# A change to a kernel

A Trainium2 kernel in Tile. Each change is traced through the code before it is run; then its result is given, and at the end why.

## The inputs

From the reference program:

~~~python
D_MODEL = 1024
BATCH = 1
SEQ = 1024
DEPTH = 1
GRID_W = 64
CTX_LEN = 256
EPS = 1e-6
SSD_HEADS = 16
SSD_HEAD_DIM = 64
SSD_INNER = SSD_HEADS * SSD_HEAD_DIM
SSD_GROUPS = 2
SSD_HPG = SSD_HEADS // SSD_GROUPS
SSD_STATE = 128
SSD_CONV = 3
SSD_CHUNK = 128
BC_WIDTH = SSD_GROUPS * SSD_STATE
XBC_WIDTH = SSD_INNER + 2 * BC_WIDTH
DA_HEADS = 4
DA_QK_DIM = 64
DA_V_DIM = 2 * DA_QK_DIM
DA_INNER = DA_HEADS * DA_V_DIM
Q_BLOCK = 128
ROPE_BASE = 10000.0
ROPE_AXIS_DIM = DA_QK_DIM // 2
MIX_WIDTH = SSD_INNER + DA_INNER
SPLITS = (SSD_INNER,
          SSD_INNER + XBC_WIDTH,
          SSD_INNER + XBC_WIDTH + 2 * SSD_HEADS,
          SSD_INNER + XBC_WIDTH + 2 * SSD_HEADS + DA_INNER,
          SSD_INNER + XBC_WIDTH + 2 * SSD_HEADS + 2 * DA_INNER)
IN_WIDTH = SPLITS[-1] + DA_INNER
D_FF = 2816
FFN_CONV = 3
kernel_name = 'hybrid_ssd_diffattn_dit_block'
F32 = jnp.float32
_first_inputs = setup_inputs
~~~

The reference program's inputs, by name, type and shape:

~~~text
x: float32 [1, 1024, 1024]
c: float32 [1, 1024]
ctx: float32 [1, 256, 1024]
c_ctx: float32 [1024]
w_mod: float32 [1, 1024, 6144]
b_mod: float32 [1, 6144]
norm1_g: float32 [1, 1024]
w_in: float32 [1, 1024, 4128]
conv_w: float32 [1, 3, 1536]
conv_b: float32 [1, 1536]
a_log: float32 [1, 2, 16]
dt_bias: float32 [1, 2, 16]
d_skip: float32 [1, 2, 16]
ssd_norm_g: float32 [1, 1024]
lam_q1: float32 [1, 64]
lam_k1: float32 [1, 64]
lam_q2: float32 [1, 64]
lam_k2: float32 [1, 64]
subln_g: float32 [1, 128]
w_out: float32 [1, 1536, 1024]
norm2_g: float32 [1, 1024]
w_up: float32 [1, 1024, 5632]
ffn_conv_w: float32 [1, 3, 2816]
ffn_conv_b: float32 [1, 2816]
w_down: float32 [1, 2816, 1024]
final_g: float32 [1024]
~~~

## The kernel

This version passes the check below. Parts that the changes do not touch are left out, as marked.

~~~python
import math
from contextlib import ExitStack
import numpy as np
import concourse.bass as bass
import concourse.tile as tile
from concourse import mybir
F32 = mybir.dt.float32
F32R = mybir.dt.float32r
AF = mybir.ActivationFunctionType
ALU = mybir.AluOpType
AX = mybir.AxisListType
PSUM = bass.MemoryType.PSUM
DRAM = bass.MemoryType.DRAM
P = 128
D = 1024
KT = D // P
SEQ = 1024
CTX = 256
TOK = SEQ + CTX
NT = TOK // P
CT = CTX // P
NL = SEQ // P
NH = 16
HD = 64
INNER = 1024
NG = 2
NS = 128
DA_H = 4
QK = 64
VD = 128
FF = 2816
NJ = FF // P
EPS = 1e-6
LAM_INIT = 0.8 - 0.6 * math.exp(-0.3 * 0)
GRID_W = 64
A_FILL = 0.9
# ... lines 37 to 44 stand in the diff
G_BUFS = 3
HB_BUFS = 2
Z_BUFS = 2
T_BUFS = 2
S_COST = 3.4
M_COST = 1.2
G_LONG = 3.3
G_A = 1.1
G_B = 2.3
N_EARLY = 2
E_B22 = "gvgv"
E_S1 = "vvvv"
E_T1 = "vvvv"
E_S3 = "vvvv"
E_S2 = "vvvv"
E_T2 = "vvvv"
E_T3 = "vvvv"
E_S4 = "gvgg"
# ... lines 63 to 71 left out
def r32(ap):
    return ap.bitcast(F32)
class Prog:
    def __init__(self, tc, io, dbg=None):
        self.tc, self.nc, self.io, self.dbg = tc, tc.nc, io, dbg or {}
        self.pin = False
    def pool(self, es, name, bufs=1, side="left", space=None):
        kw = dict(name=name, bufs=bufs, reuse_waits="tile")
        if space is not None:
            kw["space"] = space
        if space is None:
            kw["side"] = side
        if space is DRAM:
            kw.pop("reuse_waits")
        return es.enter_context(self.tc.tile_pool(**kw))
    def stat_pool(self, es, name, bufs):
        p = self.pool(es, name, bufs, space=PSUM)
        return lambda n: p.tile([P, 512], F32, tag="st", name=n)
    def split(self, hi, lo, src, lo_eng=None):
        nc = self.nc
        nc.scalar.copy(hi, src)
        (lo_eng or nc.vector).tensor_tensor(out=lo, in0=src, in1=hi, op=ALU.subtract)
    def load_w(self, src, kt=KT, w=P, gain=None):
        nc, wp = self.nc, self.wp
        raw = wp.tile([P, kt, w], F32, tag="raw", bufs=self.w_raw, name="w_raw")
        hi = wp.tile([P, kt, w], F32R, tag="hi", bufs=self.w_split, name="w_hi")
        lo = wp.tile([P, kt, w], F32R, tag="lo", bufs=self.w_split, name="w_lo")
        nc.sync.dma_start(raw, src)
        if gain is not None:
            nc.gpsimd.tensor_tensor(out=raw, in0=raw, in1=gain.unsqueeze(2).broadcast_to([P, kt, w]), op=ALU.mult)
        self.split(hi, lo, raw, nc.gpsimd)
        return hi, lo
    def pe(self, ins):
        if self.pin:
            self.tc.keep_in_program_order(ins)
        return ins
    def mm(self, out, lhsT, rhs, start=True, stop=True):
        self.pe(self.nc.tensor.matmul(out, lhsT=lhsT, rhs=rhs, start=start, stop=stop))
    def mm3(self, out, lhs, rhs, first, last):
        self.mm(out, lhs[0], rhs[0], first, False)
        self.mm(out, lhs[1], rhs[0], False, False)
        self.mm(out, lhs[0], rhs[1], False, last)
    def dense(self, out, w, xhi, xlo, t0, n):
        kt = w[0].shape[1]
        for k in range(kt):
            self.mm3(out, (w[0][:, k, :], w[1][:, k, :]),
                     (xhi[:, k, t0:t0 + n], xlo[:, k, t0:t0 + n]), k == 0, k == kt - 1)
    def col_sums(self, sp, pp, src):
        *_, part = self.col_sum_steps(sp, pp, src, len(src))
        return part
    def col_sum_steps(self, sp, pp, src, n):
        nc = self.nc
        for i, s in enumerate(src):
# ... lines 125 to 127 left out
            yield
            if i == 0:
                ps = pp("cs_ps")
            j = i % 4
            self.pe(nc.tensor.matmul(ps[32 * j:32 * j + 32, :m], lhsT=self.ones[:, :32], rhs=sq[:, :m], start=i < 4,
                                     stop=i >= n - 4, tile_position=(0, 32 * j)))
        part = sp.tile([P, 512], F32, name="part", bufs=1)
        nc.scalar.copy(part[:, :m], ps[:, :m])
        yield part[:, :m]
    def col_rstd(self, sp, pp, part, n_feat, s0=None):
        nc = self.nc
        nb = part.shape[-1] // P
        ps = pp("cr_ps")
        rhs = self.inv32[:, 0:2] if s0 is None else self.gsel
        w = 2 if s0 is None else 4
        for b in range(nb):
            self.mm(ps[:, b * w:b * w + w], part[:, b * P:(b + 1) * P], rhs)
        rs = sp.tile([P, 4, w], F32, name="rcol", bufs=2)
        rs = rs[:, :nb, :]
        ms = ps[:, :nb * w].rearrange("p (b w) -> p b w", w=w)
        if s0 is None:
            nc.scalar.activation(rs, ms, AF.Sqrt, bias=self.eps[:, 0:1], scale=1.0 / n_feat)
        else:
            nc.vector.tensor_tensor(out=rs, in0=s0, in1=s0, op=ALU.mult)
            nc.vector.tensor_scalar_mul(rs, rs, n_feat * EPS)
            nc.vector.tensor_tensor(out=rs, in0=ms, in1=rs, op=ALU.add)
            nc.scalar.activation(rs, rs, AF.Sqrt, scale=1.0 / n_feat)
        nc.vector.reciprocal(out=rs, in_=rs)
        return rs
    def bcast_cols(self, sp, pp, rs, h):
        nc = self.nc
        dg = sp.tile([P, 4, P], F32, name="dg", bufs=self.dg_bufs)
        nb = rs.shape[1]
        for b in range(nb):
            nc.vector.tensor_scalar_mul(dg[:, b, :], self.ident, rs[:, b, h:h + 1])
        ps = pp("bc_ps")
        ps = ps[:, :nb * P]
        self.mm(ps, self.ones, dg[:, :nb, :].rearrange("p b t -> p (b t)"))
        return ps
    def rstd_steps(self, sp, pp, src, n, n_feat, out=None):
        for part in self.col_sum_steps(sp, pp, src, n):
            yield
        rs = self.col_rstd(sp, pp, part, n_feat)
        yield
        bc = self.bcast_cols(sp, pp, rs, 0)
        if out is None:
            out = sp.tile([P, 512], F32, name="rs", bufs=2)
        out = out[:, :bc.shape[-1]]
        self.nc.scalar.copy(out, bc)
        yield out
    def token_rstd(self, sp, pp, src, n_feat):
        *_, out = self.rstd_steps(sp, pp, src, len(src), n_feat)
        return out
    def build(self):
        with ExitStack() as es:
# ... lines 183 to 191 stand in the diff
            self.pin, self.rest = True, False
            at = self.attention(att)
            z = self.zproj(hw)
            self.run(at, z, A_FILL, False)
            hw.close()
            sd = self.ssd(ssd)
            self.run(at, sd, B_FILL, True)
            self.pin = False
            att.close()
            e_pa.close()
            def ssd_rest():
                self.rest = True
                for _ in sd:
                    pass
                ssd.close()
            with ExitStack() as e:
                self.mixffn(e, ssd_rest, e_pm)
    def run(self, at, filler, fill, drain):
        debt = 0.0
        for tile_no, gap in at:
            debt += fill * gap
            while debt > 0:
                cost = next(filler, None)
                if cost is None:
# ... lines 216 to 219 left out
    def consts(self, es):
        nc, io = self.nc, self.io
        cp = self.cp = self.pool(es, "cp")
        self.dp = self.pool(es, "dp", space=DRAM)
        self.w_raw, self.w_split = 2, 3
        self.sq_bufs = self.dg_bufs = 2
        def ld(name, shape, src=None, eng=None):
            t = cp.tile(shape, F32, name="c_" + name)
            (eng or nc.gpsimd).dma_start(t, io[name] if src is None else src)
            return t
        self.cc = cp.tile([P, KT, 2], F32, name="cc")
        nc.scalar.dma_start(self.cc[:, :, 0], io["c_col"])
        nc.scalar.dma_start(self.cc[:, :, 1], io["cctx_col"])
        self.masks = ld("masks", [P, 3, P], eng=nc.scalar)
        self.ident, self.tri_f, self.tri_b = (self.masks[:, i, :] for i in range(3))
# ... lines 235 to 237 left out
        nc.vector.tensor_reduce(out=self.gsel, in_=self.ident.rearrange("p (g r) -> p g r", r=32), axis=AX.X, op=ALU.add)
# ... lines 239 to 243 left out
        self.bmod = ld("bmod", [P, 48])
        self.g1 = ld("g1", [P, KT])
# ... lines 246 to 253 left out
        bc = lambda n: io[n].broadcast_to([P, 32])
        self.alog = ld("alog", [P, 32], bc("alog"))
        self.dtb = ld("dtb", [P, 32], bc("dtb"))
        self.dsk = ld("dskp", [P, 2, NH], io["dskp"].broadcast_to([P, 2, NH]))
        lamv = self.lamv = cp.tile([P, 4, QK], F32, name="lamv")
        for i, n in enumerate(("lq1", "lk1", "lq2", "lk2")):
            nc.gpsimd.dma_start(lamv[:, i, :], io[n].broadcast_to([P, QK]))
        self.sc = cp.tile([P, KT, 2], F32, name="sc")
        nc.scalar.activation(self.sc, self.cc, AF.Silu)
        self.s0 = cp.tile([P, NL, DA_H], F32, name="s0")
        self.modc = cp.tile([P, 2, 16], F32, name="modc")
        self.modl = cp.tile([P, 32], F32, name="modl")
        self.amod = cp.tile([P, 2, KT], F32, name="amod")
        self.vd = self.dp.tile([DA_H, 2, P, NT, VD], F32R, name="vd")
        self.qd = self.dp.tile([2, 4, 2, 2, 32, SEQ], F32R, name="qd")
        self.kd = self.dp.tile([2, 4, 2, 2, 32, TOK], F32R, name="kd")
        self.xtok = self.dp.tile([NT, P, INNER], F32, name="xtok")
        self.btok = self.dp.tile([NT, P, NG * NS], F32, name="btok")
        self.bt = self.dp.tile([NG, P, SEQ], F32, name="bt")
        self.ct = self.dp.tile([NG, P, SEQ], F32, name="ct")
        self.zt = self.dp.tile([KT, P, SEQ], F32, name="zt")
        self.gd = self.dp.tile([NL, NG, P, 8, P], F32, name="gd")
        self.hbd = self.dp.tile([NT, P, INNER], F32, name="hbd")
        self.yd = self.dp.tile([KT, P, SEQ], F32, name="yd")
        self.od = self.dp.tile([DA_H, P, SEQ], F32, name="od")
        self.x1d = self.dp.tile([KT, P, SEQ], F32, name="x1d")
        self.gf_d = self.dp.tile([NJ, P, SEQ], F32, name="gf_d")
        self.atd = self.dp.tile([2, P, P], F32, name="atd")
    def consts_late(self):
        nc, cp = self.nc, self.cp
        for t in (self.convw, self.convb, self.gs):
            nc.vector.tensor_scalar_mul(t, t, 0.5)
        self.aneg = cp.tile([P, 32], F32, name="aneg")
        nc.scalar.activation(self.aneg, self.alog, AF.Exp)
        nc.vector.tensor_scalar_mul(self.aneg, self.aneg, -1.0)
        self.dsum = self.dsk[:, 0, :]
        nc.vector.tensor_add(self.dsum, self.dsum, self.dsk[:, 1, :])
        self.subg8 = cp.tile([P, 1], F32, name="subg8")
        nc.vector.tensor_scalar_mul(self.subg8, self.subg, 1.0 - LAM_INIT)
        lj = cp.tile([P, 2, QK], F32, name="lj")
        ls = cp.tile([P, 2], F32, name="ls")
        for i in range(2):
            nc.vector.tensor_tensor(out=lj[:, i, :], in0=self.lamv[:, 2 * i, :], in1=self.lamv[:, 2 * i + 1, :], op=ALU.mult)
        nc.vector.tensor_reduce(out=ls, in_=lj, axis=AX.X, op=ALU.add)
        nc.scalar.activation(ls, ls, AF.Exp)
        self.nlam = cp.tile([P, 1], F32, name="nlam")
        nc.vector.tensor_sub(self.nlam, ls[:, 1:2], ls[:, 0:1])
        nc.vector.tensor_scalar_add(self.nlam, self.nlam, -LAM_INIT)
    def startup(self, es):
        nc, io = self.nc, self.io
        self.hlp = self.pool(es, "hl", side="right")
        hl = self.hl = [self.hlp.tile([P, KT, SEQ], F32R, name=f"hl{i}") for i in range(2)]
        self.hc_es = ExitStack()
# ... lines 307 to 383 stand in the diff
        raw = self.vwp.tile([P, KT, 272], F32, name="vraw", bufs=1)
        w = [self.vwp.tile([P, KT, 272], F32R, name=f"vw{i}", bufs=2) for i in range(2)]
        nc.sync.dma_start(raw, self.io["wV"][half])
        self.split(w[0], w[1], raw, nc.gpsimd)
        self.vws.append(w)
        return w
# ... lines 390 to 396 stand in the diff
    def decay_prep(self, gp, c, g):
        nc = self.nc
        i, r0 = c + CT, c * NH + g * 8
        R = gp.tile([P, 2, 8, P], F32, name="R", bufs=2)
        for d in range(2):
            nc.sync.dma_start(R[:, d], self.atd[d][r0:r0 + 8].unsqueeze(0).broadcast_to([P, 8, P]))
            a_s = self.acum[:, d, i, g * 8:g * 8 + 8].unsqueeze(2).broadcast_to([P, 8, P])
            nc.gpsimd.tensor_tensor(out=R[:, d], in0=R[:, d], in1=a_s, op=ALU.add)
        nc.vector.tensor_tensor(out=R[:, 0], in0=R[:, 0], in1=R[:, 1], op=ALU.max)
        nc.scalar.activation(R[:, 0], R[:, 0], AF.Exp, scale=-1.0)
        for o, d, tri in ((1, 0, self.tri_f), (0, 1, self.tri_b)):
            for h in range(8):
                dt = self.dtt[:, d, i, g * 8 + h:g * 8 + h + 1]
                nc.vector.scalar_tensor_tensor(out=R[:, o, h, :], in0=R[:, 0, h, :], scalar=dt, in1=tri,
# ... lines 411 to 423 stand in the diff
                if ctx:
                    pc = pp.tile([P, 512], F32, tag="sm", name="pc")
                    self.dense(pc[:, :CTX], w, *hc, 0, CTX)
                for t in range(2):
                    self.dense(pl[:, t * 512:(t + 1) * 512], w, *hl, t * 512, 512)
# ... lines 429 to 461 stand in the diff
            prep = iter([(c, g) for c in range(NL) for g in range(NG)])
            gp = self.pool(e, "gpp")
            with ExitStack() as e2:
                rp = self.pool(e2, "rp", 2)
                cs = rp.tile([P, 2, SEQ], F32, bufs=1, name="cs")
                nc.sync.dma_start(cs, io["rope"])
                for pair in range(2):
                    for u0, ctx, dst in ((U_K, True, self.kd), (U_Q, False, self.qd)):
                        (ca, la), (cb, lb) = unit(u0 + 2 * pair, ctx), unit(u0 + 2 * pair + 1, ctx)
                        def put(ab, r, t0, n):
                            hi = rp.tile([P, 512], F32R, name="rhi", bufs=3)
                            lo = rp.tile([P, 512], F32R, name="rlo", bufs=3)
                            if ctx:
                                self.split(hi[:, :n], lo[:, :n], r)
                            else:
                                nc.scalar.mul(hi[:, :n], r, QK ** -0.5)
                                nc.vector.scalar_tensor_tensor(out=lo[:, :n], in0=r, scalar=QK ** -0.5, in1=hi[:, :n],
                                                               op0=ALU.mult, op1=ALU.subtract)
                            for s, t in ((0, hi), (1, lo)):
                                nc.sync.dma_start(r32(dst[pair, :, s, ab, :, t0:t0 + n]), r32(t[:, :n]))
                        if ctx:
                            put(0, ca[:, :CTX], 0, CTX)
                            put(1, cb[:, :CTX], 0, CTX)
                        base = CTX if ctx else 0
                        for t in range(2):
                            sl = slice(t * 512, (t + 1) * 512)
                            cos, sin = cs[:, 0, sl], cs[:, 1, sl]
                            tm = [rp.tile([P, 512], F32, name=f"tm{i}") for i in range(4)]
                            for o, a, c in ((0, la, cos), (1, lb, sin), (2, lb, cos), (3, la, sin)):
                                nc.vector.tensor_tensor(out=tm[o], in0=a[:, sl], in1=c, op=ALU.mult)
                            nc.gpsimd.tensor_tensor(out=tm[0], in0=tm[0], in1=tm[1], op=ALU.subtract)
                            nc.gpsimd.tensor_tensor(out=tm[2], in0=tm[2], in1=tm[3], op=ALU.add)
                            put(0, tm[0], base + t * 512, 512)
                            put(1, tm[2], base + t * 512, 512)
                        if pair == 0 and ctx:
                            self.dt_prep(pp)
                        else:
                            for _ in range(4):
                                self.decay_prep(gp, *next(prep))
            for a in prep:
                self.decay_prep(gp, *a)
            with ExitStack() as e2:
                cvp = self.pool(e2, "cv", 2)
                def to_tok(u, y):
                    st = cvp.tile([P, NT, P], F32, name="st")
                    for i0 in range(0, NT, 4):
                        n = min(4, NT - i0)
                        pt = pp.tile([P, 4, P], F32, tag="tr", name="ptr")
                        for i in range(n):
                            nc.tensor.transpose(pt[:, i, :], y[:, (i0 + i) * P:(i0 + i + 1) * P], self.ident)
                        nc.any.tensor_copy(out=st[:, i0:i0 + n, :], in_=pt[:, :n, :])
# ... lines 513 to 516 left out
                    nc.sync.dma_start(dst.rearrange("t p f -> p t f"), st)
                prev = None
                for u in range(12):
                    ctx = u < U_C
                    pc, pl = unit(u, ctx)
                    if prev:
                        to_tok(*prev)
                    y = cvp.tile([P, TOK], F32, bufs=4, name="y")
                    prev = (u, y) if ctx else None
                    for ps, o, n in ((pc, 0, CTX), (pl, CTX, SEQ)):
                        if ps is None:
                            continue
                        ys = y[:, o:o + n]
                        nc.scalar.activation(ys, ps[:, :n], AF.Identity, bias=self.convb[:, u:u + 1],
                                             scale=self.convw[:, 1, u:u + 1])
                        nc.vector.scalar_tensor_tensor(out=ys[:, 1:], in0=ps[:, 0:n - 1], scalar=self.convw[:, 0, u:u + 1],
                                                       in1=ys[:, 1:], op0=ALU.mult, op1=ALU.add)
                        nc.vector.scalar_tensor_tensor(out=ys[:, :n - 1], in0=ps[:, 1:n], scalar=self.convw[:, 2, u:u + 1],
                                                       in1=ys[:, :n - 1], op0=ALU.mult, op1=ALU.add)
                        th = cvp.tile([P, SEQ], F32, name="th")
                        nc.scalar.activation(th[:, :n], ys, AF.Tanh)
                        nc.vector.scalar_tensor_tensor(out=ys, in0=th[:, :n], scalar=1.0, in1=ys, op0=ALU.add, op1=ALU.mult)
# ... lines 539 to 544 stand in the diff
        self.ea = self.acum
        nc.scalar.activation(self.ea, self.acum, AF.Exp)
        nc.vector.tensor_add(self.modl, self.modl, self.bmod[:, 16:48])
        self.gate2, self.shift3, self.gate5 = self.modl[:, 0:8], self.modl[:, 8:16], self.modl[:, 24:32]
        self.a2 = cp.tile([P, KT], F32, name="a2")
        nc.vector.scalar_tensor_tensor(out=self.a2, in0=self.modl[:, 16:24], scalar=1.0, in1=self.g2,
                                       op0=ALU.add, op1=ALU.mult)
    def dt_prep(self, pp):
        nc, cp = self.nc, self.cp
        dt = self.dtt
        SH = [P, 2, NT, NH]
        bias = self.dtb.rearrange("p (d h) -> p d h", d=2).unsqueeze(2).broadcast_to(SH)
        an = self.aneg.rearrange("p (d h) -> p d h", d=2).unsqueeze(2).broadcast_to(SH)
        with ExitStack() as e:
            tp = self.pool(e, "dtp")
            t = [tp.tile(SH, F32, name=f"dt{i}") for i in range(4)]
            v = nc.vector
            v.tensor_tensor(out=dt, in0=dt, in1=bias, op=ALU.add)
# ... lines 563 to 567 left out
            v.tensor_tensor(out=t[1], in0=t[0], in1=t[1], op=ALU.mult)
            v.tensor_tensor(out=t[2], in0=t[1], in1=t[1], op=ALU.mult)
            v.tensor_scalar_mul(t[3], t[2], 1.0 / 17)
            for c in (15, 13, 11, 9, 7, 5, 3):
                v.scalar_tensor_tensor(out=t[3], in0=t[3], scalar=1.0 / c, in1=t[2], op0=ALU.add, op1=ALU.mult)
            v.scalar_tensor_tensor(out=t[3], in0=t[3], scalar=1.0, in1=t[1], op0=ALU.add, op1=ALU.mult)
            v.tensor_scalar_max(dt, dt, 0.0)
            v.scalar_tensor_tensor(out=dt, in0=t[3], scalar=2.0, in1=dt, op0=ALU.mult, op1=ALU.add)
            self.acum = cp.tile(SH, F32, name="acum")
            da, acum, atot = t[0], self.acum, t[2]
            v.tensor_tensor(out=da, in0=dt, in1=an, op=ALU.mult)
            self.dte = cp.tile(SH, F32, name="dte")
            self.cd = cp.tile(SH, F32, name="cd")
            for d, tri in ((0, self.tri_f), (1, self.tri_b)):
                for lhs, o in ((tri, acum), (self.ones, atot)):
                    ps = pp.tile([P, 512], F32, tag="tr", name="psd")
                    nc.tensor.matmul(ps[:, :160], lhsT=lhs, rhs=da[:, d].rearrange("p t h -> p (t h)"), start=True, stop=True)
                    v.tensor_copy(o[:, d].rearrange("p t h -> p (t h)"), ps[:, :160])
                ps = pp.tile([P, 512], F32, tag="tr", name="psa")
                nc.tensor.matmul(ps[:, :P], lhsT=da[:, d, CT:, :].rearrange("p t h -> p (t h)"), rhs=tri, start=True, stop=True)
# ... lines 588 to 592 left out
            v.tensor_tensor(out=self.dte, in0=self.dte, in1=dt, op=ALU.mult)
            nc.scalar.activation(self.cd, atot, AF.Exp)
    def zproj(self, es):
        nc = self.nc
        zp = self.pool(es, "zp", 2, side="right")
        for u in range(KT):
            w = self.load_w(self.io["wU"][U_Z + u])
            for t in range(2):
                p = self.pm.tile([P, 512], F32, tag="mm", name="pz")
                sl = slice(t * 512, (t + 1) * 512)
                for k in range(KT):
                    self.mm3(p, (w[0][:, k, :], w[1][:, k, :]), (self.hl[0][:, k, sl], self.hl[1][:, k, sl]),
                             k == 0, k == KT - 1)
                    if k < KT - 1:
                        yield 0.65
                zo = zp.tile([P, 512], F32, name="zo")
                nc.scalar.activation(zo, p, AF.Tanh, scale=0.5)
                nc.vector.scalar_tensor_tensor(out=zo, in0=zo, scalar=1.0, in1=p, op0=ALU.add, op1=ALU.mult)
                nc.sync.dma_start(self.zt[u][:, sl], zo)
                yield 0.65
    def attention(self, es):
        nc = self.nc
        ap = self.pool(es, "ap", 2)
        heads = {}
        def load_head(h):
            pair, hh = divmod(h, 2)
            S, K = [], []
            for c in range(2):
                hc = 2 * hh + c
                s = ap.tile([P, SEQ], F32R, name="S")
                nc.sync.dma_start(r32(s), r32(self.qd[pair, hc].rearrange("a b r t -> (a b r) t")))
                k2 = []
                for part in range(2):
                    kt = ap.tile([P, TOK], F32R, name=f"K{part}")
                    for dup in range(2):
                        nc.sync.dma_start(r32(kt[dup * 64:(dup + 1) * 64, :]),
                                          r32(self.kd[pair, hc, part].rearrange("b r t -> (b r) t")))
                    k2.append(kt)
                S.append(s), K.append(k2)
            v = []
            for s in range(1 if h >= F32_FROM else 2):
                vt = ap.tile([P, NT, VD], F32R, name=f"V{s}")
                nc.sync.dma_start(r32(vt), r32(self.vd[h, s]))
                v.append(vt)
            return S, K, v
        def scores(n, c, st):
            h, qt = divmod(n, NL)
            S, K, _ = heads[h]
            sc = self.pa.tile([P, TOK], F32, tag="sc", name="sc", bufs=1)
            for o, w in ((0, 512), (512, 512), (1024, 256)):
                for i in range(2):
                    self.mm(sc[:, o:o + w], S[c][:, qt * P:(qt + 1) * P], K[c][i][:, o:o + w], i == 0, i == 1)
            et = ap.tile([P, TOK], F32, name="et", bufs=3)
            acc = self.s0[:, qt, h:h + 1] if c == 0 else st[:, 4:5]
            nc.vector.tensor_reduce(out=st[:, c:c + 1], in_=sc, axis=AX.X, op=ALU.max, negate=True)
            nc.scalar.activation(et, sc, AF.Exp, bias=st[:, c:c + 1], accum_out=acc)
            return et
        def weigh(n, st, ex):
            h, qt = divmod(n, NL)
            nc.vector.reciprocal(out=st[:, 5:6], in_=st[:, 4:5])
            nc.vector.scalar_tensor_tensor(out=st[:, 6:7], in0=st[:, 5:6], scalar=self.nlam[:, 0:1],
                                           in1=self.s0[:, qt, h:h + 1], op0=ALU.mult, op1=ALU.mult)
            nc.vector.scalar_tensor_tensor(out=ex[0], in0=ex[1], scalar=st[:, 6:7], in1=ex[0], op0=ALU.mult, op1=ALU.add)
            return ex[0]
        def transpose(n, w, wt, gi):
            m = 4 if gi < 2 else 2
            tr = self.pa.tile([P, 4, P], F32, tag="tr", name="tr")
            for i in range(m):
                kt = gi * 4 + i
                self.pe(nc.tensor.transpose(tr[:, i, :], w[:, kt * P:(kt + 1) * P], self.ident))
            qi = n % 2
            hi, lo = (t[:, :m, qi * P:(qi + 1) * P] for t in wt[gi])
            if n // NL >= F32_FROM:
                (nc.scalar.copy if WT_ENG[gi] == "a" else nc.vector.tensor_copy)(r32(hi), tr[:, :m, :])
            else:
                self.split(hi, lo, tr[:, :m, :])
        def values(n, wt):
            h, qt = divmod(n, NL)
            v = heads[h][2]
            po = self.pa.tile([P, 512], F32, tag="tr", name="po")
            for kt in range(NT):
                g, i = divmod(kt, 4)
                if h >= F32_FROM:
                    self.mm(po[:, :256], r32(v[0][:, kt, :]), r32(wt[g][0][:, i, :]), kt == 0, kt == NT - 1)
                    continue
                self.mm3(po[:, :256], (v[0][:, kt, :], v[1][:, kt, :]), (wt[g][0][:, i, :], wt[g][1][:, i, :]),
                         kt == 0, kt == NT - 1)
            oo = ap.tile([P, 256], F32, name="oo")
            nc.scalar.copy(oo, po[:, :256])
            nc.sync.dma_start(self.od[h][:, (qt - 1) * P:(qt + 1) * P], oo)
        n_all = DA_H * NL
        wt, done, prev = None, None, None
        for n in range(n_all + 2):
            if n < n_all:
                if n % NL == 0:
                    heads[n // NL] = load_head(n // NL)
                if n == 0:
                    yield n, FIRST_GAP
                st = ap.tile([P, 8], F32, name="stat", bufs=4)
                e0 = scores(n, 0, st)
            if done is not None:
# ... lines 694 to 696 left out
            else:
                long = True
                yield n, G_LONG if n < n_all else 2.0
            if prev is not None:
                m, pst, pex = prev
                w = weigh(m, pst, pex)
            if n < n_all:
                e1 = scores(n, 1, st)
            if prev is not None:
                if m % 2 == 0:
                    wt = [[ap.tile([P, 4, 256], F32R, name=f"wt{s}", bufs=4) for s in range(2)] for _ in range(3)]
                for gi in range(2):
                    transpose(m, w, wt, gi)
                yield n, G_A if long else G_B
                transpose(m, w, wt, 2)
                if m % 2 == 1:
                    done = (m, wt)
                yield n, G_A if long else G_B
            prev = (n, st, [e0, e1]) if n < n_all else None
    def ssd(self, es):
        nc = self.nc
        sp = self.pool(es, "sp", 2, side="right")
        def bc_h(t, d, i):
            return t[:, d, i, :].unsqueeze(2).broadcast_to([P, NH, HD])
# ... lines 721 to 728 left out
        def state_prep(d, i, xt):
            xw = sp.tile([P, INNER], F32, name="xw")
            nc.gpsimd.tensor_tensor(out=h3(xw), in0=h3(xt), in1=bc_h(self.dte, d, i), op=ALU.mult)
            return xw
        def state(d, i, prev, xw, bt):
            hn = sp.tile([P, INNER], F32, name="H0" if d == 0 else "hb", bufs=2 if d == 0 else HB_BUFS)
            if prev is not None:
                nc.gpsimd.tensor_tensor(out=h3(hn), in0=h3(prev), in1=bc_h(self.cd, d, i), op=ALU.mult)
            for g in range(NG):
                sl = slice(g * 512, (g + 1) * 512)
                s = self.pm.tile([P, 512], F32, tag="mm", name="s")
                self.mm(s, bt[:, g * NS:(g + 1) * NS], xw[:, sl])
                if prev is None:
                    nc.vector.tensor_copy(hn[:, sl], s)
                else:
                    nc.vector.tensor_tensor(out=hn[:, sl], in0=hn[:, sl], in1=s, op=ALU.add)
            return hn
        def bwd(i):
            xt, bt = load_tok(i)
            xw = state_prep(1, i, xt)
            def go():
# ... lines 750 to 752 left out
                yield S_COST
            return go
        def fwd(i, tok):
            xt, bt = tok or load_tok(i)
            xw = state_prep(0, i, xt)
            def go():
                self.Hf = state(0, i, self.Hf, xw, bt)
                yield S_COST
            return go
        chunk = {}
        def main(c, g):
            i, cs, ks = c + CT, slice(c * P, (c + 1) * P), slice(4 * g, 4 * g + 4)
# ... lines 765 to 776 left out
            nc.sync.dma_start(zc, self.zt[ks, :, cs].rearrange("k p t -> p k t"))
            G = sp.tile([P, 8, P], F32, name="G", bufs=G_BUFS)
            nc.sync.dma_start(G, self.gd[c, g])
            def go():
                xg = slice(g * 512, (g + 1) * 512)
                e = [{"p": nc.gpsimd, "d": nc.vector}[x] for x in (ENG_R if self.rest else ENG_B)]
                if g == 0:
                    ps = self.pm.tile([P, NG, P], F32, tag="mm", name="scs")
                    for gg in range(NG):
                        self.mm(ps[:, gg, :], bl[:, gg, :], cl[:, gg, :])
                    sc = sp.tile([P, NG, P], F32, name="sc")
                    nc.scalar.copy(sc, ps)
                    chunk[c, "s"] = sc
                    yield M_COST * 0.44
                nc.vector.tensor_tensor(out=G, in0=G, in1=chunk[c, "s"][:, g, :].unsqueeze(1).broadcast_to([P, 8, P]),
                                        op=ALU.mult)
                ts = []
                for d, st in ((0, self.Hf), (1, hb)):
                    po = self.pm.tile([P, 512], F32, tag="mm", name="yo")
                    self.mm(po, cl[:, g, :], st[:, xg])
                    t = sp.tile([P, 8, HD], F32, name=f"t{d}", bufs=T_BUFS)
                    if e[d] is nc.gpsimd:
                        nc.scalar.copy(t.rearrange("p h d -> p (h d)"), po)
                    src = t if e[d] is nc.gpsimd else h3(po)
                    e[d].tensor_tensor(out=t, in0=src, in1=self.ea[:, d, i, 8 * g:8 * g + 8].unsqueeze(2)
                                       .broadcast_to([P, 8, HD]), op=ALU.mult)
# ... lines 803 to 819 left out
        def finish():
            yg, zc, ks, cs, e = late.pop(0)
            pt = self.pm.tile([P, 4, P], F32, tag="mm", name="yt")
# ... lines 823 to 832 left out
        late = []
# ... lines 834 to 850 left out
    def mixffn(self, es, ssd_rest, e_pm):
        nc, io = self.nc, self.io
# ... lines 853 to 856 left out
        self.wp, self.w_split = self.pool(e_o, "wo"), 2
        p2 = self.stat_pool(e_p2, "mop", 3)
# ... lines 859 to 893 left out
        sp = self.pool(e_mx, "mx", 2, side="right")
# ... lines 895 to 912 left out
        st = bank = lambda name: pu.tile([P, 512], F32, tag="b", name=name)
        tpool = [self.pool(es, "tp0", 4)]
        wp = self.pool(es, "wu")
# ... lines 916 to 922 left out
        def parts(src, lo_eng=None):
            kt = src.shape[1]
            hi, lo = (wp.tile([P, 4, P], F32R, name=n, bufs=3)[:, :kt, :] for n in ("whi", "wlo"))
# ... lines 926 to 933 left out
        def mix(t, ysr, each, half=lambda: None):
            ys, rs = ysr
            for dt in range(KT):
                raw = raw_w(io["wO"][dt][:, 0:8, :])
                p = bank("pb")
                for c in range(2):
                    ks = slice(4 * c, 4 * c + 4)
# ... lines 941 to 963 left out
        def each1(dt):
# ... lines 965 to 967 left out
            rs = step(n2[0])
# ... lines 969 to 976 left out
        class Unit:
# ... lines 978 to 996 left out
            def p2(u, keep=False):
# ... lines 998 to 1001 left out
            def add(u, name, in0, in1):
# ... lines 1003 to 1050 left out
        rs = step(n2[1])
# ... lines 1052 to 1115 left out
        xs = [[], []]
# ... lines 1117 to 1122 left out
        for t in range(2):
# ... lines 1124 to 1131 left out
            for dt in range(KT):
# ... lines 1133 to 1136 left out
                for b in range(nblk):
# ... lines 1138 to 1143 left out
                    if t and dt == 0 and b < 3:
                        rs = step(fn[0])
# ... lines 1146 to 1215 left out
def kernel(**inputs):
# ... lines 1217 to 1220 left out
    io = {n: nc.dram_tensor(n, a.shape, mybir.dt.from_np(a.dtype), kind="ExternalInput").ap() for n, a in arrays.items()}
    io["outT"] = nc.dram_tensor("outT", (KT, P, SEQ), F32, kind="ExternalOutput").ap()
# ... lines 1223 to 1227 left out
~~~

## The check

Each version is built for the chip and then run in the instruction-level simulator with its race detector on. The run must end, and the outputs must be finite and agree with the reference within bounds. A version can fail by a data race, a semaphore race, a deadlock, NaN or inf, wrong values, a read of memory that it has not written, or a refusal by the build. The simulator fills memory that was never written with NaN and refuses most reads of bytes that still belong to an earlier tile. Tile gives a tile its slot at its first write; tiles of one tag take their slots in the order in which the code first writes them, while other ready work may be reordered; a deadlock over slots is found when the kernel is built.

## Change 1, to the kernel above

~~~diff
--- before.py
+++ after.py
@@ -37,8 +37,11 @@
 ENG_B = "ppppdp"
 ENG_R = "pdppdp"
 LAG = 1
+M_RATE = 2, 1
 WM_BUFS = 4
-N_PRE = 4
+N_PRE = 5
+LATE0 = 6
+LATE_N = 4
 F32_FROM = 2
 WT_ENG = "aad"
 AHEAD = 1
@@ -183,9 +186,8 @@
             self.consts(es)
             hw, att, ssd = ExitStack(), ExitStack(), ExitStack()
             self.startup(hw)
-            self.wp = self.pool(hw, "wp", side="right")
             with ExitStack() as e:
-                self.inproj(e)
+                self.inproj(e, hw)
             e_pm, e_pa = ExitStack(), ExitStack()
             self.pm = self.pool(e_pm, "pm", 3, space=PSUM)
             self.pa = self.pool(e_pa, "pa", 2, space=PSUM)
@@ -307,77 +309,92 @@
         hcp = self.pool(self.hc_es, "hc")
         hc = self.hc = [hcp.tile([P, KT, CTX], F32R, name=f"hc{i}") for i in range(2)]
         self.vw_es, self.vps_es = ExitStack(), ExitStack()
-        self.vps = self.pool(self.vps_es, "vps", 4, space=PSUM)
+        self.vps = self.pool(self.vps_es, "vps", 5, space=PSUM)
         self.vwp, self.vws = self.pool(self.vw_es, "vwp"), []
-        with ExitStack() as e:
-            sp = self.pool(e, "st", 2, side="right")
-            pp = self.pool(e, "stp", 1, space=PSUM)
-            p2 = self.stat_pool(e, "stq", 2)
-            xc = sp.tile([P, KT, CTX], F32, bufs=1, name="xc")
-            nc.sync.dma_start(xc, io["ctxT"])
-            xl = sp.tile([P, KT, SEQ], F32, bufs=1, name="xl")
-            for t in range(2):
-                for k in range(0, KT, 4):
-                    sl = (slice(None), slice(k, k + 4), slice(t * 512, (t + 1) * 512))
-                    nc.sync.dma_start(xl[sl], io["xT"][sl])
-            parts = ((1, xc, hc, 0, CTX), (0, xl, hl, 0, 512), (0, xl, hl, 512, 512))
-            def mod_mm(g):
-                pm = pp.tile([P, 256], F32, name="pm")
-                nc.vector.memset(pm, 0.0)
-                for k in range(KT):
-                    wm = sp.tile([P, D], F32, bufs=WM_BUFS, name="wm")
-                    nc.sync.dma_start(wm, io["wmA"][g, k])
-                    for j in range(4):
-                        nc.tensor.matmul(pm[32 * j:32 * j + 2, :], lhsT=self.sc[:, k, :],
-                                         rhs=wm[:, j * 256:(j + 1) * 256], start=k == 0, stop=k == KT - 1,
-                                         tile_position=(0, 32 * j))
-                return pm
-            def mod(g, pm):
-                msb = sp.tile([P, 256], F32, bufs=1, name="msb")
-                nc.vector.tensor_copy(msb, pm)
-                pt = pp.tile([P, 2, P], F32, name="pt")
-                for b in range(2):
-                    nc.tensor.transpose(pt[:, b, :], msb[:, b * P:(b + 1) * P], self.ident)
-                for v in range(2):
-                    pick = lambda t: t.rearrange("p (s g q b) -> p s g q b", s=2, g=2, q=2)[:, :, g]
-                    for s in range(2):
-                        nc.vector.tensor_tensor(
-                            out=pick(self.modc[:, v, :])[:, s],
-                            in0=pt.rearrange("p b (s q r) -> p s q b r", s=2, q=2)[:, s, :, :, v],
-                            in1=pick(self.bmod[:, 0:16])[:, s], op=ALU.add)
-                    ks = slice(4 * g, 4 * g + 4)
-                    nc.vector.scalar_tensor_tensor(out=self.amod[:, v, ks], in0=self.modc[:, v, 8 + 4 * g:12 + 4 * g],
-                                                   scalar=1.0, in1=self.g1[:, ks], op0=ALU.add, op1=ALU.mult)
-            def normed(x, t0, n):
-                rs = self.token_rstd(sp, p2, [x[:, k, t0:t0 + n] for k in range(KT)], D)
-                for k in range(KT):
-                    xs = x[:, k, t0:t0 + n]
-                    (nc.gpsimd if k % 3 == 2 else nc.vector).tensor_tensor(out=xs, in0=xs, in1=rs, op=ALU.mult)
-            def modulated(g):
-                for v, x, (hi, lo), t0, n in parts:
-                    for k in range(4 * g, 4 * g + 4):
-                        xa = x[:, k, t0:t0 + n]
-                        nc.vector.tensor_scalar(out=xa, in0=xa, scalar1=self.amod[:, v, k:k + 1],
-                                                scalar2=self.modc[:, v, k:k + 1], op0=ALU.mult, op1=ALU.add)
-                        self.split(hi[:, k, t0:t0 + n], lo[:, k, t0:t0 + n], xa, nc.gpsimd if k % 2 else nc.vector)
-            for v, x, h, t0, n in parts:
-                normed(x, t0, n)
-            pm = mod_mm(0)
-            w = self.load_v(0)
-            mod(0, pm)
-            modulated(0)
-            pm = mod_mm(1)
-            self.pvs = [self.vps.tile([P, 512], F32, name="pv") for _ in range(N_PRE)]
-            for i in range(N_PRE):
-                self.v_part(i, w, 0)
-            mod(1, pm)
-            modulated(1)
-        self.consts_late()
-    def v_part(self, i, w, k0):
+        self.st_es, wm_es = ExitStack(), ExitStack()
+        sp = self.pool(self.st_es, "st", 2, side="right")
+        p2 = self.stat_pool(self.st_es, "stq", 2)
+        xl = sp.tile([P, KT, SEQ], F32, bufs=1, name="xl")
+        mp = self.pool(wm_es, "wm", side="right")
+        pp = self.pool(wm_es, "stp", 1, space=PSUM)
+        xc = mp.tile([P, KT, CTX], F32, name="xc")
+        nc.sync.dma_start(xc, io["ctxT"])
+        def load_x(t):
+            for k in range(0, KT, 4):
+                sl = (slice(None), slice(k, k + 4), slice(t * 512, (t + 1) * 512))
+                nc.sync.dma_start(xl[sl], io["xT"][sl])
+        parts = ((1, xc, hc, 0, CTX), (0, xl, hl, 0, 512), (0, xl, hl, 512, 512))
+        srcs = [[x[:, k, t0:t0 + n] for k in range(KT)] for v, x, h, t0, n in parts]
+        load_x(0)
+        def mod_mm(g):
+            pm = pp.tile([P, 256], F32, tag="m", name="pm")
+            nc.vector.memset(pm, 0.0)
+            for k in range(KT):
+                wm = mp.tile([P, D], F32, bufs=WM_BUFS, name="wm")
+                self.wm_load = nc.sync.dma_start(wm, io["wmA"][g, k])
+                for j in range(4):
+                    nc.tensor.matmul(pm[32 * j:32 * j + 2, :], lhsT=self.sc[:, k, :],
+                                     rhs=wm[:, j * 256:(j + 1) * 256], start=k == 0, stop=k == KT - 1,
+                                     tile_position=(0, 32 * j))
+            return pm
+        def mod(g, pm):
+            msb = mp.tile([P, 256], F32, name="msb")
+            nc.vector.tensor_copy(msb, pm)
+            pt = pp.tile([P, 2, P], F32, tag="m", name="pt")
+            for b in range(2):
+                nc.tensor.transpose(pt[:, b, :], msb[:, b * P:(b + 1) * P], self.ident)
+            for v in range(2):
+                pick = lambda t: t.rearrange("p (s g q b) -> p s g q b", s=2, g=2, q=2)[:, :, g]
+                for s in range(2):
+                    nc.vector.tensor_tensor(
+                        out=pick(self.modc[:, v, :])[:, s],
+                        in0=pt.rearrange("p b (s q r) -> p s q b r", s=2, q=2)[:, s, :, :, v],
+                        in1=pick(self.bmod[:, 0:16])[:, s], op=ALU.add)
+                ks = slice(4 * g, 4 * g + 4)
+                nc.vector.scalar_tensor_tensor(out=self.amod[:, v, ks], in0=self.modc[:, v, 8 + 4 * g:12 + 4 * g],
+                                               scalar=1.0, in1=self.g1[:, ks], op0=ALU.add, op1=ALU.mult)
+        def scaled(i, rs):
+            for k, xs in enumerate(srcs[i]):
+                (nc.gpsimd if k % 3 == 2 else nc.vector).tensor_tensor(out=xs, in0=xs, in1=rs, op=ALU.mult)
+        def modulated(g, i):
+            v, x, (hi, lo), t0, n = parts[i]
+            for k in range(4 * g, 4 * g + 4):
+                xa = x[:, k, t0:t0 + n]
+                nc.vector.tensor_scalar(out=xa, in0=xa, scalar1=self.amod[:, v, k:k + 1],
+                                        scalar2=self.modc[:, v, k:k + 1], op0=ALU.mult, op1=ALU.add)
+                self.split(hi[:, k, t0:t0 + n], lo[:, k, t0:t0 + n], xa, nc.gpsimd if k % 2 else nc.vector)
+        def late():
+            for rs in self.rstd_steps(sp, p2, srcs[2], KT, D):
+                yield
+            scaled(2, rs)
+            modulated(0, 2)
+            yield
+            modulated(1, 2)
+            yield
+        for i in range(2):
+            scaled(i, self.token_rstd(sp, p2, srcs[i], D))
+        pm = mod_mm(0)
+        w = self.load_v(0)
+        mod(0, pm)
+        modulated(0, 0)
+        modulated(0, 1)
+        pm = mod_mm(1)
+        with self.tc.issue_after(self.wm_load.ins):
+            self.load_v(1)
+            load_x(1)
+        self.pvs = {(0, i): self.vps.tile([P, 512], F32, name="pv") for i in range(N_PRE)}
+        for i in range(N_PRE):
+            self.v_part(0, i, 0)
+        mod(1, pm)
+        modulated(1, 0)
+        modulated(1, 1)
+        wm_es.close()
+        self.late = late()
+    def v_part(self, half, i, k0):
         h = self.hc if i < CT else self.hl
-        t0 = (i if i < CT else i - CT) * P
+        w, t0 = self.vws[half], (i if i < CT else i - CT) * P
         for k in range(k0, k0 + 4):
-            self.mm3(self.pvs[i][:, :272], (h[0][:, k, t0:t0 + P], h[1][:, k, t0:t0 + P]),
+            self.mm3(self.pvs[half, i][:, :272], (h[0][:, k, t0:t0 + P], h[1][:, k, t0:t0 + P]),
                      (w[0][:, k, :], w[1][:, k, :]), k == 0, k == KT - 1)
     def load_v(self, half):
         nc = self.nc
@@ -390,7 +407,7 @@
     def mod_rest(self, mp, scb, c):
         nc = self.nc
         wt = mp.tile([P, D], F32, bufs=2, name="wt")
-        nc.sync.dma_start(wt, self.io["wmB"][c])
+        self.wm_load = nc.sync.dma_start(wt, self.io["wmB"][c])
         jk = mp.tile([P, D], F32, bufs=1, name="jk")
         nc.vector.scalar_tensor_tensor(out=jk, in0=wt, scalar=1.0, in1=scb, op0=ALU.mult, op1=ALU.mult,
                                        accum_out=self.modl[:, c:c + 1])
@@ -411,13 +428,17 @@
                                                op0=ALU.mult, op1=ALU.mult)
         nc.gpsimd.tensor_tensor(out=R[:, 0], in0=R[:, 0], in1=R[:, 1], op=ALU.add)
         nc.sync.dma_start(self.gd[c, g], R[:, 0])
-    def inproj(self, es):
+    def inproj(self, es, e_wp):
         nc, io, dp = self.nc, self.io, self.dp
         hl, hc = self.hl, self.hc
         es.callback(self.hc_es.close)
-        with ExitStack() as e:
+        with ExitStack() as e, ExitStack() as e_mp:
             mod_i = iter(range(32))
+            def mods(n):
+                for _, c in zip(range(n), mod_i):
+                    self.mod_rest(mp, scb, c)
             def unit(u, ctx=True):
+                mods(M_RATE[1])
                 w = self.load_w(io["wU"][u])
                 pl = pp.tile([P, SEQ], F32, tag="lat", name="lat")
                 pc = None
@@ -429,33 +450,39 @@
                 return pc, pl
             dtt = self.dtt = self.cp.tile([P, 2, NT, NH], F32, name="dtt")
             with ExitStack() as e2:
-                vw = self.pool(e2, "vw", 1)
-                mp = self.pool(e2, "mp")
-                scb = mp.tile([P, D], F32, name="scb")
-                nc.gpsimd.dma_start(scb, io["c_row"].broadcast_to([P, D]))
-                nc.scalar.activation(scb, scb, AF.Silu)
-                for half in range(2):
-                    w = self.vws[half] if half < len(self.vws) else self.load_v(half)
-                    plain = 2 * half >= F32_FROM
-                    vst = [vw.tile([P, NT, 256], F32R, name=f"vst{i}") for i in range(2)]
-                    for i in range(NT):
-                        if len(self.pvs) <= i:
-                            self.pvs.append(self.vps.tile([P, 512], F32, name="pv"))
-                            self.v_part(i, w, 0)
-                        self.v_part(i, w, 4)
-                        pv = self.pvs[i]
-                        if plain:
-                            nc.scalar.copy(r32(vst[0][:, i, :]), pv[:, :256])
-                        else:
-                            self.split(vst[0][:, i, :], vst[1][:, i, :], pv[:, :256])
-                        nc.vector.tensor_copy(dtt[:, half, i, :], pv[:, 256:272])
-                        for m in (next(mod_i, None), next(mod_i, None)):
-                            if m is not None:
-                                self.mod_rest(mp, scb, m)
-                    self.pvs = []
-                    for hh in range(2):
-                        for s in range(1 if plain else 2):
-                            nc.sync.dma_start(r32(self.vd[2 * half + hh, s]), r32(vst[s][:, :, hh * VD:(hh + 1) * VD]))
+                vw = self.pool(e2, "vw", 3)
+                n_early = CT + NL // 2
+                order = [(half, i) for r in (range(n_early), range(n_early, NT)) for half in range(2) for i in r]
+                for n, (half, i) in enumerate(order):
+                    if n == 2 * n_early:
+                        for _ in self.late:
+                            pass
+                        self.st_es.close()
+                        self.consts_late()
+                        self.wp = self.pool(e_wp, "wp", side="right")
+                        mp = self.pool(e_mp, "mp", side="right")
+                        scb = mp.tile([P, D], F32, name="scb")
+                        nc.gpsimd.dma_start(scb, io["c_row"].broadcast_to([P, D]))
+                        nc.scalar.activation(scb, scb, AF.Silu)
+                    if (half, i) not in self.pvs:
+                        self.pvs[half, i] = self.vps.tile([P, 512], F32, name="pv")
+                        self.v_part(half, i, 0)
+                    self.v_part(half, i, 4)
+                    if LATE0 <= n < 2 * n_early:
+                        for _ in range(LATE_N):
+                            next(self.late, None)
+                    pv = self.pvs.pop((half, i))
+                    vst = [vw.tile([P, 256], F32R, name=f"vst{s}") for s in range(1 if 2 * half >= F32_FROM else 2)]
+                    if len(vst) == 1:
+                        nc.scalar.copy(r32(vst[0]), pv[:, :256])
+                    else:
+                        self.split(*vst, pv[:, :256])
+                    nc.vector.tensor_copy(dtt[:, half, i, :], pv[:, 256:272])
+                    for s, v in enumerate(vst):
+                        nc.sync.dma_start(r32(self.vd[2 * half:2 * half + 2, s, :, i, :].rearrange("h p v -> p h v")),
+                                          r32(v.rearrange("p (h v) -> p h v", h=2)))
+                    if n >= 2 * n_early:
+                        mods(M_RATE[0])
             self.vw_es.close()
             self.vps_es.close()
             pp = self.pool(e, "ip", 2, space=PSUM)
@@ -539,6 +566,7 @@
                     if u >= U_B:
                         g = (u - U_B) % 2
                         nc.sync.dma_start((self.bt if u < U_C else self.ct)[g], y[:, CTX:])
+            mods(32)
             self.mod_finish()
     def mod_finish(self):
         nc, cp = self.nc, self.cp
~~~

### Trace

1. The diff in order.
 - Constants: `M_RATE = 2, 1`, `N_PRE = 5`, `LATE0 = 6`, `LATE_N = 4`.
 - `build`: pool `wp` is no longer opened before `inproj`, which now receives `hw`.
 - `startup`: `vps` goes from 4 to 5. Pools `st`/`stq` sit on `self.st_es`, and `wm`/`stp` on `wm_es`. `pm` and `pt` share tag "m". `xc`, `wm` and `msb` move to pool `wm`. The second half of `xl` loads later. The third part becomes the generator `late()`. `load_v(1)` is called early under `issue_after`.
 - `v_part`: keyed by (half, i).
 - `mod_rest`: keeps its DMA in `self.wm_load`.
 - `inproj`: new V order, small `vst` tiles, pools `wp`/`mp` opened at n == 12, `mods()` spread out, `consts_late` moved.

2. PSUM banks. In startup, `vps` holds 5 x [P,512] F32 = 5 banks, `stq` holds 2, and `stp` with the single tag "m" holds 1, which totals 8. Before, the count was 4 + 2 + two one-buffer tags = 8. After `st_es.close()` and `vps_es.close()`, pool `ip` needs `lat` 2 x 2 banks, `sm` 2 and `tr` 2, again 8. The total never exceeds eight.

3. Could one slot under tag "m" lock up? First writes go in the order pm(0), pt(0), pm(1), pt(1). pm(0) is last read by `tensor_copy(msb, pm)`, which precedes the transposes into pt(0). The last reader of pt(0) is the `tensor_tensor` writing `modc`, before `mod_mm(1)` begins with its memset. No tile needs its successor. The memset refills all 128 partitions before the 2-row matmuls, so `msb` reads written bytes. Each j has `start` at k == 0 in its own quadrant; the Trainium skill's PSUM page gives `first_mm` clearing per bank and quadrant, so stale bits from pt do not matter.

4. SBUF in startup. `hl` is 65536 B, `hc` 16384, and `vwp` 8704 x 5 = 43520. `st` is `xl` 32768, `part` 2048, `dg` 4096, `rs` 4096, and `sq` about 4096, with a small `rcol`. `wm` is `xc` 8192 + 4 x 4096 + `msb` 1024 = 25600. The sum is near 198000 B plus `cp`, close to 208 KiB (212992). In bytes, the old `st` held exactly `xc`, `xl`, `wm`, `msb` and the same statistics tiles, with `wp` unopened after `startup(hw)` in both versions. The difference is 0 B: every tile keeps its size and buffer count. That also bounds `cp` at about 14.5 KiB, since the earlier total fitted.

5. SBUF afterwards. For n < 12: left `hc` 16 + `vwp` 42.5 + `vw` 3 x 2 x 1 KiB = 6, right `hl` 64 + `st` 46, so 174.5 KiB plus `cp`. For n >= 12: `st` is gone, `wp` is 2x4 + 3x4 + 3x4 = 32, `mp` is `wt` 8 + `jk` 4 + `scb` 4 = 16, so 176.5 plus `cp`. During rope: `hc` 16, `gpp` 16, `rp` 8 + 6 + 6 + 16 = 36, `dtp` 6, right 112, so 186 plus `cp`, at most about 200.5 KiB. During conv: 16 + 16 + `cv` 38 + 112 = 182 plus `cp`. All fit.

6. Stack order of pools. The right side is hl, st, wm; `wm_es` closes first, then `st_es` at n == 12, then wp and mp open. The exit of the joint `with` closes `e_mp` before `e`, and `wp` stays on `hw` above `hl`, with `zp` opened after it. The left side is cp, hc, vwp, vw, where vw closes with `e2` and then `vw_es` closes. PSUM is vps, stq, stp, closed from the top. Each side is last-in first-out.

7. Is `late()` complete before its data is read? It yields 8 times in `col_sum_steps`, then for `part`, after `col_rstd`, and for `out`: 11. Two more follow after the modulations, 13 in all. With 4 per trip from n = 6: 4 at n=6, 8 at n=7, 12 at n=8, and the end at n=9. At n = 12 the loop drains any rest. `for rs in` ends holding the final `out`, not an earlier None, so `scaled(2, rs)` has a tile. Its inputs `xl[..., 512:]` come from `load_x(1)`, traced before.

8. The V order. `n_early` = 2 + 4 = 6. `order` is (0,0..5), (1,0..5), (0,6..9), (1,6..9): 20 entries. i = 5 reads latent tokens 384..511, covered by part 1. i = 6 reads 512..639, first used at n = 12 after the drain. Pre-work covers (0,0)..(0,4) with k 0..3, for which `modulated(0, 0)` and `modulated(0, 1)` are already traced. k 4..7 follow `modulated(1, ...)`. Each bank sees `start` at k == 0 and `stop` at k == 7.

9. Slots of `vps`: five are filled in startup. At n = 5, (0,5) takes the slot of (0,0), whose split and `dtt` copy were traced at n = 0. At n = 19, (1,9) takes the slot of (1,4+... ) in sequence, five entries back.

10. Correction of step 9: entry n = 19 follows entry n = 14, which is (0,8), so the slot is that one's; its readers are traced at n = 14. The conclusion is unchanged. `vws[1]` is live with `vws[0]` because `vw0` and `vw1` have bufs=2. `vraw` has one buffer and is freed by the first split.

11. `issue_after`. It orders the `vraw` and `xl` DMAs on the sync queue behind the last `wm` load. That load waits for matmuls of `wm` tile 3 in group 1, which wait for pm(1) and pt(0). None of these need `vws[1]` or the second half of `xl`. Would `late` be needed by them? It writes only `hl` beyond token 511. The edges form no cycle. Completion is covered by Tile's data dependencies, since the edge itself is NoSync.

12. The V store. `vd[2*half:2*half+2, s, :, i, :]` is [2,P,128], rearranged to [P,2,128], against `v` [P,256] split as h = column // 128. This matches the old `hh * VD` slices. Half 1 writes only s = 0, and `load_head` for h >= 2 reads only s = 0. For heads 0 and 1 both parts are written, for i = 0..9. The DRAM tile's readers overlap ten writers, which Tile tracks. `vst` with 3 slots waits for its DMA.

13. `mods`. `zip(range(n), mod_i)` exhausts `range` first and loses no item. Eight trips x 2 = 16, then one for each of 8 + 12 units reaches 32 at the 16th unit, and `mods(32)` finds none. `mp` and `scb` are assigned at n == 12, before the first call later in that trip. All 32 columns of `modl` precede `mod_finish`.

14. Moved producers. `aneg` is first read in `dt_prep`, the halved `convw` and `convb` in conv, `nlam` in attention: all after n == 12. `wp` is first used in `unit`. Engine legality: GpSimd receives only `xs`, `rs` and `xa` from SBUF; the PSUM reads in `split(*vst, pv)` use ScalarE and VectorE.

15. Forecast. No step leads to a fault. The riskiest new access is the read of `hl` tokens from 512 by `v_part` at n = 12, closed by `for _ in self.late: pass` just before it; the shared "m" bank is next, closed by its strict write and read sequence. What remains is the builder's handling of `self.wm_load.ins`, which the printed lines do not contradict. A pass is expected.

Verdict before the run: it passes the check (chance of passing: 86 in 100).

### Result

The version passed the check.

## Why change 1 passed

A near version read memory that it had not written, or went out of bounds:

~~~text
RuntimeError: Attempt to read data for sbuf tensor modl_109 (id: 29) accessed memory that's partially uninitialized
~~~

From that version to this one:

~~~diff
--- before.py
+++ after.py
@@ -436,5 +436,5 @@
             mod_i = iter(range(32))
             def mods(n):
-                for c, _ in zip(mod_i, range(n)):
+                for _, c in zip(range(n), mod_i):
                     self.mod_rest(mp, scb, c)
             def unit(u, ctx=True):
~~~

The version holds because all 32 columns of `modl` are written before `mod_finish` reads the whole tile in `nc.vector.tensor_add(self.modl, self.modl, self.bmod[:, 16:48])`. The only writer printed before that read is `mod_rest`, through `accum_out=self.modl[:, c:c + 1]`, and it runs once per index taken from `mod_i`.

The deciding line is `for _, c in zip(range(n), mod_i):`. The rule is Python's and it shows in the code: `zip` asks its arguments in order and stops at the first that is empty. With `range(n)` first, `mod_i` is not advanced on the closing attempt. The eight V trips from n = 12 write 16 columns, and the first 16 of the 20 `unit` calls write the other 16. `mods(32)` then finds nothing left.

The near version had `zip(mod_i, range(n))`. Each call took one more index and threw it away. By hand count, the V trips then drop 2, 5, 8, 11, 14, 17, 20 and 23, and the next four units drop 25, 27, 29 and 31. That leaves 12 columns unwritten, and `mods(32)` cannot restore them because the iterator is empty. Its message names `modl_109` as "partially uninitialized", which fits this read; the message does not name the instruction, so the `tensor_add` is the likely one.

On a chip. No chip run of this version is shown, and a pass in the simulator leaves that open.

The trace in hindsight. The forecast was right. Step 13 decided it: "exhausts `range` first and loses no item", with 16 + 16 = 32 columns. Step 9 was wrong with "takes the slot of (1,4+... )", and step 10 corrected it to (0,8). Step 11's "It writes only `hl` beyond token 511" is false: `late()` also rewrites `xl` from token 512 in place and writes its statistics tiles. Step 14's "only `xs`, `rs` and `xa`" is false: the split also gives GpSimd `hi` and `lo`, all in SBUF. Both conclusions stand. Step 4's "with `wp` unopened after `startup(hw)` in both versions" is false: the old `build` opened `wp` on the line after `self.startup(hw)`. Neither version has it open during `startup`, so the 0 B difference stands. Step 4 took the size of `sq` from left-out lines, and step 7's count leans on them too. The pass settles the doubt about `self.wm_load.ins` and the space sums for the build; step 15 did not rank the `modl` coverage among the risks.

To carry over. When a change spreads a shared iterator over several bounded calls, check the argument order of `zip` and count the items written against the later whole-tile read; with the iterator first, a call that ends on its bound discards one item.
